# A change to a kernel

A Trainium2 kernel in raw Bass. Each change is traced through the code before it is run; then its result is given, and at the end why.

## The inputs

From the reference program:

~~~python
D_MODEL = 2048
BATCH = 1
SEQ = 256
DEPTH = 1
GLA_HEADS = 4
GLA_DK = 256
GLA_DV = 512
GLA_GATE_RANK = 16
GLA_GATE_TEMP = 16.0
GLA_CHUNK = 64
DSA_HEADS = 16
DSA_HEAD_DIM = 128
IDX_HEADS = 16
IDX_DIM = 64
DSA_TOPK = 256
DSA_QBLOCK = 128
MEM_LEN = 256
XATTN_HEADS = 4
XATTN_HEAD_DIM = D_MODEL // XATTN_HEADS
PEER_HEADS = 8
PEER_NKEYS = 128
PEER_NEXPERTS = PEER_NKEYS * PEER_NKEYS
PEER_KEY_DIM = 256
PEER_HALF = PEER_KEY_DIM // 2
PEER_TOPK = 16
PEER_BLOCK = 64
ROPE_THETA = 10000.0
RMS_EPS = 1e-6
IN_WIDTHS = (
    GLA_HEADS * GLA_DK,
    GLA_HEADS * GLA_DK,
    GLA_HEADS * GLA_DV,
    GLA_HEADS * GLA_DV,
    GLA_GATE_RANK,
    DSA_HEADS * DSA_HEAD_DIM,
    DSA_HEAD_DIM,
    DSA_HEAD_DIM,
    IDX_HEADS * IDX_DIM,
    IDX_DIM,
    IDX_HEADS,
    D_MODEL,
    D_MODEL,
)
IN_DIM = sum(IN_WIDTHS)
kernel_name = "hybrid_gla_dsa_peer_block"
_drawn_inputs = setup_inputs
def setup_inputs(seed: int = 0) -> dict:
    key = jax.random.key(seed)
    ks = jax.random.split(key, 24)
    f32 = jnp.float32
    D = D_MODEL
    L = DEPTH
    def nrm(k, shape, scale):
        return jax.random.normal(k, shape, f32) * scale
    def gain(k, shape):
        return 1.0 + 0.02 * jax.random.normal(k, shape, f32)
    return {
        "x": nrm(ks[0], (BATCH, SEQ, D), 1.0),
        "mem": nrm(ks[1], (BATCH, MEM_LEN, D), 1.0),
        "positions": jnp.broadcast_to(jnp.arange(SEQ, dtype=jnp.int32), (BATCH, SEQ)),
        "norm_mix_g": gain(ks[2], (L, D)),
        "w_in": nrm(ks[3], (L, D, IN_DIM), D ** -0.5),
        "gla_gate_w2": nrm(ks[4], (L, GLA_GATE_RANK, GLA_HEADS * GLA_DK), GLA_GATE_RANK ** -0.5),
        "gla_gate_b": nrm(ks[5], (L, GLA_HEADS * GLA_DK), 0.1),
        "gla_head_norm_g": gain(ks[6], (L, GLA_HEADS, GLA_DV)),
        "w_proj_gla": nrm(ks[7], (L, GLA_HEADS * GLA_DV, D), (GLA_HEADS * GLA_DV) ** -0.5),
        "w_proj_dsa": nrm(ks[8], (L, DSA_HEADS * DSA_HEAD_DIM, D), (DSA_HEADS * DSA_HEAD_DIM) ** -0.5),
        "w_out": nrm(ks[9], (L, D, D), D ** -0.5),
        "norm_x_g": gain(ks[10], (L, D)),
        "norm_mem_g": gain(ks[11], (L, D)),
        "w_xq": nrm(ks[12], (L, D, XATTN_HEADS * XATTN_HEAD_DIM), D ** -0.5),
        "w_xk": nrm(ks[13], (L, D, XATTN_HEADS * XATTN_HEAD_DIM), D ** -0.5),
        "w_xv": nrm(ks[14], (L, D, XATTN_HEADS * XATTN_HEAD_DIM), D ** -0.5),
        "w_xo": nrm(ks[15], (L, XATTN_HEADS * XATTN_HEAD_DIM, D), (XATTN_HEADS * XATTN_HEAD_DIM) ** -0.5),
        "norm_ffn_g": gain(ks[16], (L, D)),
        "peer_wq": nrm(ks[17], (L, D, PEER_HEADS * PEER_KEY_DIM), D ** -0.5),
        "peer_sub_keys": nrm(ks[18], (L, PEER_HEADS, 2, PEER_NKEYS, PEER_HALF), PEER_HALF ** -0.5),
        "peer_u": nrm(ks[19], (L, PEER_NEXPERTS, D), D ** -0.5),
        "peer_v": nrm(ks[20], (L, PEER_NEXPERTS, D), 0.5),
        "norm_final_g": gain(ks[21], (D,)),
    }
def setup_inputs(seed=0):
    import zlib
    import numpy as np
    out = dict(_drawn_inputs(seed))
    spreads = {}
    factors = {'gla_head_norm_g': 2.787,
     'norm_x_g': 4.819,
     'norm_mem_g': 3.886,
     'norm_final_g': 7.622,
     'norm_ffn_g': 5.867}
    for name, (base, spread) in spreads.items():
        noise = np.random.default_rng([zlib.crc32(name.encode()), seed]).standard_normal(out[name].shape)
        drawn = base * np.exp(spread * noise) if base else spread * noise
        out[name] = jnp.asarray(drawn.astype(out[name].dtype))
    for name, factor in factors.items():
        out[name] = (out[name] * factor).astype(out[name].dtype)
    return out
~~~

## The kernel

This version passes the check below. Parts that the changes do not touch are left out, as marked.

~~~python
from contextlib import ExitStack, contextmanager
import numpy as np
import concourse.bass as bass
from concourse import mybir
F32 = mybir.dt.float32
F32R = mybir.dt.float32r
I32 = mybir.dt.int32
U32 = mybir.dt.uint32
ALU = mybir.AluOpType
ACT = mybir.ActivationFunctionType
AX = mybir.AxisListType
P = 128
T = 256
TT = T // P
D = 2048
KT = D // P
CH = 256
UQ = 4
UK = KT // UQ
EPS = 1e-6
GLA_H, DK, DV, RANK = 4, 256, 512, 16
GATE_TEMP = 16.0
DSA_H, DH, IDX_H, IDX_D = 16, 128, 16, 64
TOPK = min(256, T // 4)
XH, XD = 4, D // 4
PEER_H, NKEYS, PTOP = 8, 128, 16
GROUPS = TT * PEER_H
RING = 8
BATCH = 4
VCOLS = D // 2
SPREAD = 16
COL = {}
_at = 0
for _name, _w in (("g_q", GLA_H * DK), ("g_k", GLA_H * DK), ("g_v", GLA_H * DV), ("g_r", GLA_H * DV), ("g_low", RANK),
                  ("d_q", DSA_H * DH), ("d_k", DH), ("d_v", DH), ("i_q", IDX_H * IDX_D), ("i_k", IDX_D), ("i_w", IDX_H),
                  ("gate_a", D), ("gate_b", D)):
    COL[_name] = _at
    _at += _w
IN_DIM = _at
IQ = 0
DQ = IQ + 2
GB = DQ + 4
GL = GB + 8
GA = GL + 12
XK = GA + 8
WO = XK + 4
XV = WO + 4
XQ = XV + 4
XO = XQ + 4
PQ = XO + 4
END = PQ + 4
LEVELS = (64, 32, 16, 8, 4, 2, 1)
C_IDENT = 0
C_MASK = P
C_COLS = C_MASK + P * len(LEVELS)
C_IOTA = C_COLS + 8
C_END = C_IOTA + NKEYS
INV_D, SGN_D, INV_I, SGN_I, EPSC = range(C_COLS, C_COLS + 5)
G_MIX, G_X, G_MEM, G_FFN, G_HEAD, G_BIAS, G_ROWS = 0, 16, 32, 48, 64, 80, 88
TWO_PI_1 = 6.28125
TWO_PI_2 = 0.00193500518798828125
TWO_PI_3 = 2 * np.pi - TWO_PI_1 - TWO_PI_2
ROUND = 1.5 * 2.0 ** 23
PI = 3.1415925
HIDDEN = -1.0e38
TAKEN = -3.0e38
NEG = -1.0e30
def constants():
    c = np.zeros((P, C_END), np.float32)
    c[:, C_IDENT:C_IDENT + P] = np.eye(P, dtype=np.float32)
    j, i = np.arange(P)[:, None], np.arange(P)[None, :]
    for n, m in enumerate(LEVELS):
        c[:, C_MASK + n * P:C_MASK + (n + 1) * P] = (j // (2 * m) == i // (2 * m)) & (j % (2 * m) < m) & (i % (2 * m) >= m)
# ... lines 74 to 79 left out
    c[:, C_IOTA:] = np.arange(NKEYS, dtype=np.float32)
    return c
class Chain:
    def __init__(self, eng, sem, apart):
        self.eng, self.sem, self.apart, self.base, self.n = eng, sem, apart, 0, 0
    def __call__(self, ins):
        ins.then_inc(self.sem, 1)
        self.n += 1
        self.apart(self.sem, self.base + self.n)
# ... lines 89 to 109 left out
def hybrid_block(nc, a):
    ctx = ExitStack()
    sems = {}
    def sem(name):
        if name not in sems:
            sems[name] = ctx.enter_context(nc.semaphore(name))
        return sems[name]
    base = (nc.sbuf_base + 63) // 64 * 64
    K = 1024
    def sb(name, shape, at, dt=F32):
        return nc.alloc_sbuf_tensor_at("b_" + name, [P] + list(shape), dt, offset=base + int(at))[:]
    RAW, HI, LO, ACTV, ATTN, HT, SCR, MRG, WRK, SML = (0, 32 * K, 48 * K, 64 * K, 96 * K, 128 * K, 144 * K, 160 * K,
# ... lines 122 to 177 left out
    sims = sb("sims", [GROUPS, 2, NKEYS], SCR)
    R = MRG + 4 * K
    sc = sb("sc", [2, NKEYS], R)
    sc2 = sb("sc2", [2, NKEYS], R + K)
    cand = sb("cand", [PTOP, PTOP], R + 2 * K)
    cand2 = sb("cand2", [PTOP, PTOP], R + 3 * K)
    u_ring = sb("u_ring", [RING, D], ACTV)
    spread = sb("spread", [T, NKEYS], RAW)
    row_hot = sb("row_hot", [RING, NKEYS], MRG)
    col_hot = sb("col_hot", [SPREAD, NKEYS], MRG + 8 * K)
    e_hi = sb("e_hi", [2, BATCH, T], MRG, F32R)
    e_lo = sb("e_lo", [2, BATCH, T], MRG + 8 * K, F32R)
    v_raw = sb("v_raw", [4, VCOLS], HT)
    v_hi = sb("v_hi", [2, VCOLS], SCR, F32R)
    v_lo = sb("v_lo", [2, VCOLS], SCR + 8 * K, F32R)
    gfin = sb("gfin", [D], HT)
    consts = sb("consts", [C_END], SML)
    s1 = SML + 4 * ((C_END + 7) // 8 * 8)
    ones = sb("ones", [T], s1)
    gains = sb("gains", [G_ROWS], s1 + K)
    g_low = sb("g_low", [T], s1 + K + 384)
    rstd = sb("rstd", [T], s1 + 2 * K + 384)
    masked = sb("masked", [TT, P], s1 + 3 * K + 384)
    sg = sb("sg", [2, 2, T], s1 + 4 * K + 384)
    gain_rows = sb("gain_rows", [P], s1 + 4 * K + 384)
    w2 = sb("w2", [GLA_H * DK], WRK + 11.5 * K)
    isel_all = sb("isel_all", [2, GROUPS * PTOP], s1 + 4 * K + 384)
    w_all = sb("w_all", [GROUPS * PTOP], s1 + 6 * K + 384)
    turned = sb("turned", [3, T], SML + 4 * C_MASK)
    onehot = sb("onehot", [PTOP, PTOP], s1)
    idx_all = sb("idx_all", [GROUPS * PTOP], s1 + K + 384, U32)
    gates_all = sb("gates_all", [GROUPS * PTOP], s1 + 2 * K + 384)
    s0 = s1 + 3 * K + 384
    tv = sb("tv", [2, PTOP], s0)
    ti = sb("ti", [2, PTOP], s0 + 128, U32)
    tif = sb("tif", [2, PTOP], s0 + 256)
    cv = sb("cv", [PTOP], s0 + 384)
    ci = sb("ci", [PTOP], s0 + 448, U32)
    cpart = sb("cpart", [2, PTOP], s0 + 512, U32)
    cpartf = sb("cpartf", [2, PTOP], s0 + 640)
    s2 = s1 + 8 * K + 384
    negmax = sb("negmax", [8], s2)
    psums = sb("psums", [8], s2 + 32)
    prec = sb("prec", [8], s2 + 64)
    gsum = sb("gsum", [8], s2 + 96)
    stat = sb("stat", [8], s2 + 128)
# ... lines 224 to 229 stand in the diff
    def const(n):
        return consts[:, n:n + 1]
    def mask(n):
        return consts[:, C_MASK + n * P:C_MASK + (n + 1) * P]
    bank = [nc.alloc_psum_tensor(f"bank{n}", [P, 512], F32)[:] for n in range(8)]
    proj = [bank[c].rearrange("p (n t) -> p n t", n=2) for c in range(2)]
    w_landed = [sem(f"w_landed{s}") for s in range(2 * UQ)]
    w_high = sem("w_high")
    w_split = sem("w_split")
    units_used = sem("units_used")
    bank_free = [sem(f"bank_free{c}") for c in range(2)]
    def unit(p, c, q=0):
        return 8 * p + 4 * c + q
    def halves(x, m):
        return x.rearrange("p a (n s m) -> p (a n) s m", s=2, m=m)
    def load_pair(sp, apart, p, sources):
        for c, (w, col) in enumerate(sources):
            rows = w.rearrange("(q k p) n -> q p k n", q=UQ, p=P)
            for q in range(UQ):
                apart(w_split, unit(p, c, q) - 2 * UQ + 1)
                sp.dma_start(raw[:, UQ * c + q], rows[q][:, :, bass.ds(col, CH)]).then_inc(w_landed[UQ * c + q], 16)
    def split_high(act, p, c):
        for q in range(UQ):
            act.wait_ge(w_landed[UQ * c + q], p * 16 + 16)
            wait(act, units_used, unit(p, c, q) - UQ + 1)
            act.activation(w_hi[:, q], raw[:, UQ * c + q], ACT.Copy).then_inc(w_high, 1)
    def split_low(dve, p, c):
        for q in range(UQ):
            dve.wait_ge(w_high, unit(p, c, q) + 1)
            dve.tensor_tensor(w_lo[:, q], raw[:, UQ * c + q], w_hi[:, q].bitcast(F32), ALU.subtract).then_inc(w_split, 1)
    def multiply(pe, p, c, hi, lo, tokens_out=False):
        wait(pe, bank_free[c], p)
        for q in range(UQ):
            pe.wait_ge(w_split, unit(p, c, q) + 1)
            for n in range(2):
                for k in range(UK):
                    kt = UK * q + k
                    for t, (x, w) in enumerate(((hi, w_hi), (lo, w_hi), (hi, w_lo))):
                        if tokens_out:
# ... lines 269 to 296 left out
    def squared(eng, tag, q):
# ... lines 298 to 300 left out
        elif q % 2:
# ... lines 302 to 342 left out
    TURNED = ("x", "mem")
    def turn_in(pe, tag, src, steps=range(8)):
        before = nth(TURNED, tag, 8)
        for j in steps:
            wait(pe, sem("copied_in"), before + j - 3 if j > 3 else 0)
# ... lines 348 to 352 left out
    def copy_in(act, tag, dst, steps=range(8)):
        before = nth(TURNED, tag, 8)
        for j in steps:
            act.wait_ge(sem("turned_in"), before + j + 1)
# ... lines 357 to 374 left out
    def _(sp):
        apart = Apart(sp, w_split)
        sp.dma_start(xN, a["x"][0].rearrange("(t p) d -> p t d", p=P)).then_inc(sem("x_landed"), 16)
        sp.wait_ge(sem("x_landed"), 16)
        for i in range(2):
            load_pair(sp, apart, IQ + i, [(w_in, COL["i_q"] + (2 * i + c) * CH) for c in range(2)])
        def stream(first, lo, hi, w, col=0):
            with sp.Fori(lo, hi) as i:
                load_pair(sp, apart, first + i, [(w, i * 2 * CH + col + c * CH) for c in range(2)])
        def gated(first, gate, w):
            with sp.Fori(0, 4) as i:
                load_pair(sp, apart, i * 2 + first, [(w_in, i * 2 * CH + COL[gate] + c * CH) for c in range(2)])
                load_pair(sp, apart, i * 2 + first + 1, [(w, i * 2 * CH + c * CH) for c in range(2)])
        stream(DQ, 0, 4, w_in, COL["d_q"])
        gated(GB, "gate_b", square("w_proj_dsa"))
        with sp.Fori(0, GLA_H) as h:
            load_pair(sp, apart, h * 3 + GL, [(w_in, h * DK + COL[n]) for n in ("g_q", "g_k")])
            load_pair(sp, apart, h * 3 + GL + 1, [(w_in, h * DV + COL["g_v"] + c * CH) for c in range(2)])
            load_pair(sp, apart, h * 3 + GL + 2, [(w_in, h * DV + COL["g_r"] + c * CH) for c in range(2)])
        gated(GA, "gate_a", square("w_proj_gla"))
        for first, name in ((XK, "w_xk"), (WO, "w_out"), (XV, "w_xv"), (XQ, "w_xq"), (XO, "w_xo"), (PQ, "peer_wq")):
            stream(first, 0, 4, square(name))
        sp.wait_ge(sem("dotted"), GROUPS * PTOP)
        v_rows = a["peer_v"][0]
        def load_values(b, first=False):
            for n in range(4 * BATCH):
                if not (first and n < 4):
                    apart(sem("v_split"), b * 4 * BATCH + (n - 3))
                rows = v_rows[bass.ds(b * 2 * BATCH * P + n // 2 * P, P)]
                sp.dma_start(v_raw[:, n % 4], rows[:, n % 2 * VCOLS:(n % 2 + 1) * VCOLS]).then_inc(v_landed[n % 4], 16)
        load_values(0, first=True)
        with sp.Fori(1, NKEYS // (2 * BATCH)) as b:
            load_values(b)
        sp.wait_ge(sem("v_split"), 2 * NKEYS - 2)
        sp.dma_start(gfin, a["norm_final_g"].partition_broadcast(P)).then_inc(sem("final_gain_landed"), 16)
        for t in range(TT):
            for n in range(4):
                sp.wait_ge(sem("out_ready"), 4 * t + n + 1)
                sp.dma_start(a["out"][0, t * P:(t + 1) * P, n * 512:(n + 1) * 512], hN[:, t, n * 512:(n + 1) * 512]
                             ).then_inc(sem("out_stored"), 16)
        sp.wait_ge(sem("out_stored"), 16 * TT * 4)
    @block.gpsimd
    def _(pool):
        apart = Apart(pool, sem("keep_ready"))
        def drop_hidden(out, in_, fill, done):
            pool.affine_select(out=out[:, 0:P], in_=in_[:, 0:P], compare_op=ALU.is_ge, fill=fill, base=0,
                               pattern=[[-1, P]], channel_multiplier=1)
            pool.affine_select(out=out[:, P:3 * P], in_=in_[:, P:3 * P], compare_op=ALU.is_ge, fill=fill, base=P,
                               pattern=[[-1, T]], channel_multiplier=1).then_inc(done, 1)
        pool.wait_ge(sem("idx_added"), IDX_H)
        drop_hidden(sel_work, score, HIDDEN, sem("hidden_dropped"))
        pool.wait_ge(sem("selected"), 1)
        drop_hidden(keep, score, 0.0, sem("keep_ready"))
        pool.wait_ge(sem("gla_operand"), GLA_H)
        pool.dma_start(memN, a["mem"][0].rearrange("(t p) d -> p t d", p=P)).then_inc(sem("mem_landed"), 16)
        pool.wait_ge(sem("cross_out"), XH)
        pool.dma_start(skN, a["peer_sub_keys"][0].rearrange("h s n d -> n (h s) d")).then_inc(sem("keys_landed"), 16)
        normed(pool, "h3")
        pool.wait_ge(sem("h_rows"), 8)
        for t in range(TT):
            pool.dma_start(xnN[:, t], a["norm_ffn_g"][0].partition_broadcast(P)).then_inc(sem("ffn_gain_landed"), 16)
        u_rows = a["peer_u"][0]
        def gather_rows(g, slot, early=False):
            pool.wait_ge(sem("routed"), g + 1)
            if not early:
                apart(sem("dotted"), g * PTOP + (1 - RING))
            pool.tensor_copy(stage_idx[:, slot], idx_all[:, bass.ds(g * PTOP, PTOP)]).then_inc(sem("idx_staged"), 1)
            apart(sem("idx_staged"), g + 1)
            for k in range(PTOP):
                if early and k == 0:
                    pool.wait_ge(units_used, unit(PQ, 0))
                if early and k == RING // 2:
                    pool.wait_ge(units_used, unit(END, 0))
                if not early or k >= RING:
                    apart(sem("dotted"), g * PTOP + (k - RING + 1))
                pool.indirect_dma_start(u_ring[:, k % RING], None, u_rows,
                                        bass.IndirectOffsetOnAxis(ap=stage_idx[:, slot, k:k + 1], axis=0)
                                        ).then_inc(u_landed[k % RING], 16)
# ... lines 453 to 463 stand in the diff
        with pool.Fori(1, 4) as i:
            for s in range(2):
                gather_rows(i * 2 + s, s)
        gather_rows(8, 0)
        mark_places(0)
        with pool.Fori(0, 3) as i:
            for s in range(2):
                gather_rows(i * 2 + (9 + s), 1 - s)
                mark_places(i * 2 + (1 + s))
        gather_rows(15, 1)
        mark_places(7)
        mark_places(8)
        with pool.Fori(9, GROUPS) as c:
            mark_places(c)
    @block.scalar
    def _(act):
        act.dma_start(consts, a["consts"]).then_inc(sem("consts_landed"), 16)
        for dst, src in ((gain_rows[G_MIX:G_X], a["norm_mix_g"][0].rearrange("(k p) -> k p", p=P)),
                         (gain_rows[G_X:G_MEM], a["norm_x_g"][0].rearrange("(k p) -> k p", p=P)),
                         (gain_rows[G_MEM:G_FFN], a["norm_mem_g"][0].rearrange("(k p) -> k p", p=P)),
                         (gain_rows[G_FFN:G_HEAD], a["norm_ffn_g"][0].rearrange("(k p) -> k p", p=P)),
                         (gain_rows[G_HEAD:G_BIAS], a["gla_head_norm_g"][0].rearrange("h (k p) -> (h k) p", p=P)),
                         (gain_rows[G_BIAS:G_ROWS], a["gla_gate_b"][0].rearrange("(k p) -> k p", p=P)),
                         (pos_i, a["positions"][0].partition_broadcast(P))):
            act.dma_start(dst, src).then_inc(sem("gains_landed"), 16)
        act.wait_ge(sem("x_landed"), 16)
        for dst, name, w in ((0, "i_k", IDX_D), (IDX_D, "i_k", IDX_D), (P, "d_k", DH), (2 * P, "d_v", DH), (3 * P, "i_w", IDX_H),
                             (3 * P + IDX_H, "g_low", RANK)):
            act.dma_start(small_w[:, :, dst:dst + w],
                          w_in[:, COL[name]:COL[name] + w].rearrange("(k p) n -> p k n", p=P)).then_inc(sem("small_landed"), 16)
        copy_in(act, "x", hT)
        act.wait_ge(sem("copied_in"), 8)
        squares(act, "x", hT, (0, 2))
        act.wait_ge(sem("gains_turned"), 1)
        act.activation(gains, bank[7][:, 0:G_ROWS], ACT.Copy).then_inc(sem("gains_ready"), 1)
        norm_root(act, "x")
        split_high(act, 0, 0)
        operand_high(act, "x", scr, act_hi)
        for n, tab in enumerate((sin_d, cos_d, sin_i, cos_i)):
            act.wait_ge(sem("angles"), n + 1)
            act.activation(tab, tab, ACT.Sin).then_inc(sem("tables"), 1)
        def swap_halves(src, w, done):
            for s in range(0, P, w):
                o = s ^ w
                ins = act.activation(swap[s:s + w, 0:src.shape[1]], src[o:o + w], ACT.Copy)
            ins.then_inc(done, 1)
        act.wait_ge(sem("small_done"), 5)
        operand_ready(act, "x")
        swap_halves(bank[2][:, 0:T].unsqueeze(1), IDX_D // 2, sem("small_swapped"))
        act.wait_ge(sem("small_roped"), 1)
        swap_halves(bank[3][:, 0:T].unsqueeze(1), DH // 2, sem("small_swapped"))
        act.activation(vdN, bank[4][:, 0:TT * DH].rearrange("p (t d) -> p t d", t=TT), ACT.Copy)
        act.activation(idx_w, bank[5][:, 0:TT * IDX_H].rearrange("p (t h) -> p t h", t=TT), ACT.Copy, scale=IDX_H ** -0.5)
        act.activation(g_low[0:RANK], bank[7][0:RANK, 0:T], ACT.Copy).then_inc(sem("small_copied"), 1)
        def index_relu(s):
            for h in range(4 * s, 4 * s + 4):
# ... lines 520 to 537 left out
        def dsa_high(j):
            for hh in range(2):
                act.wait_ge(sem("dsa_out"), j * 2 + hh + 1)
                act.activation(att_hi[:, bass.ds(j * 2 + hh, 1)], bank[6 + hh][:, 0:T].unsqueeze(1), ACT.Copy
# ... lines 542 to 567 left out
        def gate_step(first, gate_evac=sigmoid_gate):
            def step(i):
                evacuating(act, split_high, i * 2 + first, gate_evac)
                evacuating(act, split_high, i * 2 + first + 1, nothing)
# ... lines 572 to 585 left out
        def gla_head(h):
# ... lines 587 to 622 left out
            act.activation(att_hi[:, bass.ds(h * 4, 4)], onorm, ACT.Copy).then_inc(sem("gla_high"), 1)
# ... lines 624 to 650 left out
        def run(first, lo, hi, evac):
            over(act, lo, hi, lambda i: evacuating(act, split_high, i + first, evac))
        def keys_at(i, c):
            return kcT[:, bass.ds(i * 4 + 2 * c, 2)]
        def values_at(i, c):
            return vcN[:, :, bass.ds(i * 2 * CH + c * CH, CH)]
# ... lines 657 to 683 left out
        for h in range(XH):
            def evac(p, c, h=h):
# ... lines 686 to 693 left out
                elif h >= 1:
# ... lines 695 to 721 left out
        def peer_pair(p, i, last=False):
# ... lines 723 to 727 left out
            for c in range(2):
                act.wait_ge(sem("peer_scored"), i * 2 + c + 1)
                view = bank[2 + c].rearrange("p (s t n) -> p s t n", s=2, t=TT)
                for t in range(TT):
                    dst = sims[:, bass.ds(i * 2 + (t * PEER_H + c), 1)].rearrange("p g s n -> p (g s) n")
# ... lines 733 to 738 left out
        def spread_out(c):
            for m in range(SPREAD // 4):
                act.wait_ge(sem("token_spread"), c * SPREAD + 4 * m + 4)
                act.activation(spread[:, bass.ds(c * SPREAD + 4 * m, 4)], bank[m % 2].rearrange("p (t i) -> p t i", t=4),
                               ACT.Copy).then_inc(sem("spread_copied"), 1)
        def turned_tables(t):
            act.wait_ge(sem("tables_in_bank"), t + 1)
            act.activation(turned[:, :, t * P:(t + 1) * P], bank[0][:, 0:3 * P].rearrange("p (n t) -> p n t", n=3), ACT.Copy
# ... lines 747 to 751 left out
        def split_weights_high(b, slot):
            act.activation(e_hi[:, slot], spread[:, :, bass.ds(b * BATCH, BATCH)].rearrange("p t i -> p i t"), ACT.Copy
                           ).then_inc(sem("e_high"), 1)
        def values_high(b, first=False, last=False):
            for n in range(4 * BATCH):
                act.wait_ge(v_landed[n % 4], b * 64 + (n // 4 + 1) * 16)
                if not (first and n < 2):
                    act.wait_ge(sem("v_used"), b * 4 * BATCH + (n - 1))
                act.activation(v_hi[:, n % 2], v_raw[:, n % 4], ACT.Copy).then_inc(sem("v_high"), 1)
                if n % (2 * BATCH) == 3 and not (last and n > 4):
                    par = n // (2 * BATCH)
                    if not (first and par == 0):
# ... lines 764 to 792 left out
        values_high(0, first=True)
        with act.Fori(1, NKEYS // (2 * BATCH) - 1) as b:
            values_high(b)
        values_high(NKEYS // (2 * BATCH) - 1, last=True)
        for n in (0, 1, 4, 5, 2, 3, 6):
            act.wait_ge(sem("v_used"), 2 * NKEYS - 1 + n % 4 // 2)
# ... lines 799 to 803 left out
    def _(pe):
# ... lines 805 to 888 left out
        def gated(first, lo, hi):
            def step(i):
                for c in range(2):
                    multiply(pe, i * 2 + first, c, act_hi, act_lo)
                for c in range(2):
                    project(i * 2 + first + 1, c)
# ... lines 895 to 957 left out
        def run(first, lo, hi, hi_op, lo_op, tokens_out=False):
            def step(i):
                for c in range(2):
                    multiply(pe, i + first, c, hi_op, lo_op, tokens_out)
# ... lines 962 to 1007 left out
        run(XO, 0, 2, act_hi, act_lo)
        pe.wait_ge(sem("keys_landed"), 16)
        for g in range(2 * PEER_H):
            mm = pe.transpose(bank[2 + g // 4][:, (g % 4) * P:(g % 4 + 1) * P], skN[:, g], ident)
            if g % 4 == 3:
                mm.then_inc(sem("keys_turned"), 1)
        run(XO, 2, 4, act_hi, act_lo)
        pe.wait_ge(bank_free[1], PQ)
        pe.wait_ge(sem("keys_ready"), 4)
        def turn_rows(steps):
            for j in steps:
                if j >= 4:
                    pe.wait_ge(sem("h_rows"), j - 3)
                t = j // 4
                for k in range(4):
                    mm = pe.transpose(bank[2 + j % 4][:, k * P:(k + 1) * P], hT[:, (j % 4) * 4 + k, t * P:(t + 1) * P], ident)
                mm.then_inc(sem("rows_turned"), 1)
        turn_rows(range(4))
        norm_sums(pe, "h3")
        turn_rows(range(4, 8))
        operand_ready(pe, "h3")
        def peer_pair(i):
            for c in range(2):
                multiply(pe, i + PQ, c, att_hi, att_lo)
            for c in range(2):
                pe.wait_ge(bank_free[c], i + PQ + 1)
                wait(pe, sem("sims_ready"), i * 2 + c - 1)
                for s in range(2):
                    for t in range(TT):
                        o = (s * TT + t) * NKEYS
                        mm = pe.matmul(bank[2 + c][:, o:o + NKEYS], qp[:, c, s, t * P:(t + 1) * P],
                                       skT[:, bass.ds(i * 4 + 2 * c + s, 1)].rearrange("p g n -> p (g n)"), start=True, stop=True)
                mm.then_inc(sem("peer_scored"), 1)
        peer_pair(0)
        with pe.Fori(1, 4) as i:
            peer_pair(i)
        def turn_tables(t):
            pe.wait_ge(sem("weights_ready"), (t + 1) * PEER_H)
            wait(pe, sem("spread_copied"), t * P // 4)
            for n, src in enumerate((isel_all[:, 0], isel_all[:, 1], w_all)):
                mm = pe.transpose(bank[0][:, n * P:(n + 1) * P], src[:, t * P:(t + 1) * P], ident)
            mm.then_inc(sem("tables_in_bank"), 1)
            pe.wait_ge(sem("tables_turned"), t + 1)
        def spread_weights(c, first=False):
            for k in range(SPREAD):
                if k % 4 == 0 and not (first and k < 8):
                    pe.wait_ge(sem("spread_copied"), c * (SPREAD // 4) + (k // 4 - 1))
                pe.wait_ge(sem("places_ready"), c * SPREAD + k + 1)
                pe.wait_ge(sem("rows_ready"), c * SPREAD + k + 1)
                pe.matmul(bank[k // 4 % 2][:, k % 4 * P:(k % 4 + 1) * P], col_hot[:, k], row_hot[:, k % RING], start=True,
                          stop=True).then_inc(sem("token_spread"), 1)
        def seed(banks):
            for n in banks:
                pe.matmul(bank[n], ident, hN[:, n // 4, n % 4 * 512:(n % 4 + 1) * 512], start=True, stop=False,
                          skip_group_check=True)
        def values(b, last=False):
            for n in range(4 * BATCH):
                if n % (2 * BATCH) == 0:
                    pe.wait_ge(sem("e_split"), b * 2 + (n // (2 * BATCH) + 1))
                pe.wait_ge(sem("v_split"), b * 4 * BATCH + n + 1)
                slot, i, v = n // (2 * BATCH), n // 2 % BATCH, n % 2
                for t in range(TT):
                    for e, x in ((e_hi, v_hi), (e_lo, v_hi), (e_hi, v_lo)):
                        for m in range(2):
                            mm = pe.matmul(bank[4 * t + 2 * v + m], e[:, slot, i, t * P:(t + 1) * P],
                                           x[:, v, m * 512:(m + 1) * 512], start=False,
                                           stop=(last and n >= 4 * BATCH - 2 and x is v_lo), skip_group_check=True)
                mm.then_inc(sem("v_used"), 1)
        pe.wait_ge(sem("sims_ready"), PEER_H)
        seed(range(2, 8))
        turn_tables(0)
        spread_weights(0, first=True)
        with pe.Fori(1, 8) as c:
            spread_weights(c)
        turn_tables(1)
        with pe.Fori(8, GROUPS) as c:
            spread_weights(c)
        pe.wait_ge(sem("spread_copied"), T // 4)
        seed(range(2))
        with pe.Fori(0, NKEYS // (2 * BATCH) - 1) as b:
            values(b)
        values(NKEYS // (2 * BATCH) - 1, last=True)
    @block.vector
    def _(dve):
        link = Chain(dve, sem("vector_step"), Apart(dve, sem("ones_ready")))
        dve.memset(ones, 1.0).then_inc(sem("ones_ready"), 1)
        dve.wait_ge(sem("copied_in"), 8)
        squares(dve, "x", hT, (1, 3), on_activation=False)
        dve.wait_ge(sem("gains_ready"), 1)
        norm_scale(dve, link, "x", hT, G_MIX)
        operand_low(dve, "x", scr, act_hi, act_lo)
        split_low(dve, 0, 0)
        dve.wait_ge(sem("gains_landed"), 16 * 7)
        link(dve.tensor_copy(pos_f, pos_i))
        for inv, sin_t, cos_t in ((INV_D, sin_d, cos_d), (INV_I, sin_i, cos_i)):
            link(dve.tensor_scalar(angle, pos_f, const(inv), None, ALU.mult))
            for tab, shift in ((sin_t, 0.0), (cos_t, 0.25)):
                link(dve.tensor_scalar(turns, angle, 1.0 / (2 * np.pi), shift, ALU.mult, ALU.add))
                link(dve.tensor_scalar(turns, turns, ROUND, None, ALU.add))
                link(dve.tensor_scalar(turns, turns, ROUND, None, ALU.subtract))
                link(dve.scalar_tensor_tensor(out=tab, in0=turns, scalar=-TWO_PI_1, in1=angle, op0=ALU.mult, op1=ALU.add))
                link(dve.scalar_tensor_tensor(out=tab, in0=turns, scalar=-TWO_PI_2, in1=tab, op0=ALU.mult, op1=ALU.add))
                link(dve.scalar_tensor_tensor(out=tab, in0=turns, scalar=-TWO_PI_3, in1=tab, op0=ALU.mult, op1=ALU.add))
                link(dve.tensor_scalar(tab, tab, shift * 2 * np.pi, PI, ALU.add, ALU.min))
                dve.tensor_scalar(tab, tab, -PI, None, ALU.max).then_inc(sem("angles"), 1)
        dve.wait_ge(sem("tables"), 4)
        for tab, sgn in ((sin_d, SGN_D), (sin_i, SGN_I)):
            link(dve.tensor_scalar(tab, tab, const(sgn), None, ALU.mult))
        def rope(src, n, cos_t, sin_t, out, done, bank_done=None):
            wide = [P, n, T]
            ins = dve.tensor_tensor(rot[:, 0:n], src, cos_t.unsqueeze(1).broadcast_to(wide), ALU.mult)
            if bank_done is not None:
                ins.then_inc(bank_done, 1)
            link(dve.tensor_tensor(swap[:, 0:n], swap[:, 0:n], sin_t.unsqueeze(1).broadcast_to(wide), ALU.mult))
            dve.tensor_tensor(out, rot[:, 0:n], swap[:, 0:n], ALU.add).then_inc(done, 1)
        dve.wait_ge(sem("small_swapped"), 1)
        rope(bank[2][:, 0:T].unsqueeze(1), 1, cos_i, sin_i, kiT.unsqueeze(1), sem("small_roped"))
        dve.wait_ge(sem("small_swapped"), 2)
        rope(bank[3][:, 0:T].unsqueeze(1), 1, cos_d, sin_d, kdT.unsqueeze(1), sem("small_roped"))
        def index_add(s):
# ... lines 1128 to 1170 left out
        def dsa_low(j):
            for hh in range(2):
                dve.wait_ge(sem("dsa_high"), j * 2 + hh + 1)
                o = bass.ds(j * 2 + hh, 1)
                dve.tensor_tensor(att_lo[:, o], bank[6 + hh][:, 0:T].unsqueeze(1), att_hi[:, o].bitcast(F32), ALU.subtract
# ... lines 1176 to 1195 left out
        def branch_b(i):
            def merge_b(p, c):
                multiplied(dve, p, c)
                dve.tensor_tensor(merged[:, bass.ds(i * 4 + 2 * c, 2)], proj[c], sg[:, c], ALU.mult).then_inc(bank_free[c], 1)
# ... lines 1200 to 1228 left out
        def gla_head(h):
            def level_diff(lev):
                m = P >> lev
                blocks = "p a (n m) -> p (a n) m"
                c = cum[:, bass.ds(h * 2, 2)].rearrange(blocks, m=2 * m)
                dve.tensor_tensor(decay[lev % 2].rearrange(blocks, m=2 * m), c, c[:, :, m - 1:m].broadcast_to([P, T // m, 2 * m]),
# ... lines 1235 to 1247 left out
            def levels_added(lo, hi):
                for lev in range(lo, hi):
# ... lines 1250 to 1254 left out
                    m = (mask(lev - 1) if lev < 8 else ident).unsqueeze(1).broadcast_to([P, 2, P])
# ... lines 1256 to 1281 left out
            for e in range(4):
                ins = dve.scalar_tensor_tensor(out=onorm[:, e], in0=bank[6 + e // 2][:, (e % 2) * T:(e % 2 + 1) * T],
                                               scalar=gains[:, bass.ds(h * 4 + G_HEAD + e, 1)], in1=rstd, op0=ALU.mult,
# ... lines 1285 to 1289 left out
            o = bass.ds(h * 4, 4)
# ... lines 1291 to 1294 left out
        def branch_a(i):
            def merge_a(p, c):
                multiplied(dve, p, c)
                link(dve.tensor_tensor(sg[:, c], proj[c], sg[:, c], ALU.mult))
                m = merged[:, bass.ds(i * 4 + 2 * c, 2)]
# ... lines 1300 to 1310 left out
        def run(first, lo, hi, evac=None):
            def step(i):
                def add_residual(p, c):
                    multiplied(dve, p, c)
                    r = hT[:, bass.ds(i * 4 + 2 * c, 2)]
                    dve.tensor_tensor(r, r, proj[c], ALU.add).then_inc(bank_free[c], 1)
                evacuating(dve, split_low, i + first, evac or add_residual)
# ... lines 1318 to 1367 left out
                                           op0=ALU.mult, op1=ALU.mult)
        link(ins)
        def top16(values, indices, src, rest):
            link(dve.max(values[:, 0:8], src))
            link(dve.max_index(indices[:, 0:8], values[:, 0:8], src))
            link(dve.match_replace(rest, values[:, 0:8], src, TAKEN))
            link(dve.max(values[:, 8:16], rest))
            link(dve.max_index(indices[:, 8:16], values[:, 8:16], rest))
        wide = [P, PTOP, PTOP]
        def route(g):
            at = bass.ds(g * PTOP, PTOP)
            link(dve.tensor_copy(sc, sims[:, bass.ds(g, 1)].rearrange("p g s n -> p (g s) n")))
            for s in range(2):
                top16(tv[:, s], ti[:, s], sc[:, s], sc2[:, s])
            link(dve.tensor_copy(tif, ti))
            link(dve.tensor_tensor(cand, tv[:, 0].unsqueeze(2).broadcast_to(wide), tv[:, 1].unsqueeze(1).broadcast_to(wide),
                                   ALU.add))
            wait(dve, sem("gate_exped"), g)
            top16(cv, ci, cand.rearrange("p a b -> p (a b)"), cand2.rearrange("p a b -> p (a b)"))
            dve.tensor_scalar(stat[:, 4:5], cv[:, 0:1], -1.0, None, ALU.mult).then_inc(sem("cands_ready"), 1)
            link(dve.tensor_scalar(cpart[:, 0], ci, 4, None, ALU.logical_shift_right))
            link(dve.tensor_scalar(cpart[:, 1], ci, PTOP - 1, None, ALU.bitwise_and))
            link(dve.tensor_copy(cpartf, cpart))
            for s in range(2):
                iota = consts[:, C_IOTA:C_IOTA + PTOP].unsqueeze(1).broadcast_to(wide)
                link(dve.tensor_tensor(onehot, cpartf[:, s].unsqueeze(2).broadcast_to(wide), iota, ALU.is_equal))
                link(dve.tensor_tensor(onehot, onehot, tif[:, s].unsqueeze(1).broadcast_to(wide), ALU.mult))
                link(dve.tensor_reduce(isel_all[:, s, at], onehot, AX.X, ALU.add))
            dve.scalar_tensor_tensor(out=idx_all[:, at], in0=isel_all[:, 0, at], scalar=float(NKEYS), in1=isel_all[:, 1, at],
                                     op0=ALU.mult, op1=ALU.add).then_inc(sem("routed"), 1)
            dve.wait_ge(sem("gate_exped"), g + 1)
            link(dve.reciprocal(stat[:, 5:6], stat[:, 5:6]))
            link(dve.tensor_scalar(gates_all[:, at], egate, stat[:, 5:6], None, ALU.mult))
        def dot_rows(g, t):
            for k in range(PTOP):
                dve.wait_ge(u_landed[k % RING], g * 32 + (k // RING + 1) * 16)
                u = u_ring[:, k % RING]
                dve.tensor_tensor_reduce(u, u, xnN[:, t], 1.0, 0.0, ALU.mult, ALU.add, dots[:, k:k + 1]
                                         ).then_inc(sem("dotted"), 1)
        def weigh(g):
            at = bass.ds(g * PTOP, PTOP)
            dve.wait_ge(sem("gelu_ready"), g + 1)
            dve.tensor_tensor(w_all[:, at], gelu, gates_all[:, at], ALU.mult).then_inc(sem("weights_ready"), 1)
        def mark_rows(c):
            if isinstance(c, int) and c % PEER_H == 0:
                dve.wait_ge(sem("tables_turned"), c // PEER_H + 1)
            for k in range(SPREAD):
                if not isinstance(c, int) or c > 0 or k >= RING:
                    dve.wait_ge(sem("token_spread"), c * SPREAD + (k + 1 - RING))
                token = bass.ds(c * SPREAD + k, 1)
                dve.tensor_scalar(row_hot[:, k % RING], consts[:, C_IOTA:], turned[:, 0, token], turned[:, 2, token],
                                  ALU.is_equal, ALU.mult).then_inc(sem("rows_ready"), 1)
        def split_weights_low(b, slot):
            dve.wait_ge(sem("e_high"), b + 1)
            dve.tensor_tensor(e_lo[:, slot], spread[:, :, bass.ds(b * BATCH, BATCH)].rearrange("p t i -> p i t"),
                              e_hi[:, slot].bitcast(F32), ALU.subtract).then_inc(sem("e_split"), 1)
        def values_low(b, last=False):
            for n in range(4 * BATCH):
                dve.wait_ge(sem("v_high"), b * 4 * BATCH + n + 1)
                dve.tensor_tensor(v_lo[:, n % 2], v_raw[:, n % 4], v_hi[:, n % 2].bitcast(F32), ALU.subtract
                                  ).then_inc(sem("v_split"), 1)
                if n % (2 * BATCH) == 3 and not (last and n > 4):
                    par = n // (2 * BATCH)
                    split_weights_low(b * 2 + (par + 1), 1 - par)
        run(PQ, 0, 2, nothing)
        dve.wait_ge(sem("sims_ready"), 1)
        route(0)
        run(PQ, 2, 3, nothing)
        dve.wait_ge(sem("sims_ready"), 2)
        route(1)
        evacuating(dve, split_low, PQ + 3, nothing, last=True)
        dve.wait_ge(sem("sims_ready"), PEER_H)
        dot_rows(0, 0)
        route(2)
        weigh(0)
        with link.loop(1, 8, ROUTE_PER) as g:
            dot_rows(g, 0)
            route(g + 2)
            weigh(g)
        dot_rows(8, 1)
        route(10)
        weigh(8)
        mark_rows(0)
        with link.loop(9, 14, ROUTE_PER) as g:
            dot_rows(g, 1)
            route(g + 2)
            weigh(g)
            mark_rows(g - 8)
        for g in (14, 15):
            dot_rows(g, 1)
            weigh(g)
            mark_rows(g - 8)
        mark_rows(8)
        with dve.Fori(9, GROUPS) as c:
            mark_rows(c)
        split_weights_low(0, 0)
        with dve.Fori(0, NKEYS // (2 * BATCH) - 1) as b:
            values_low(b)
        values_low(NKEYS // (2 * BATCH) - 1, last=True)
        dve.wait_ge(sem("v_used"), 2 * NKEYS)
        link(dve.tensor_copy(hN[:, 1, 3 * 512:], bank[7]))
        link(dve.tensor_tensor_reduce(hN[:, 1, 3 * 512:], hN[:, 1, 3 * 512:], hN[:, 1, 3 * 512:], 1.0, 0.0, ALU.mult, ALU.add,
                                      gsum[:, 7:8]))
        dve.wait_ge(sem("out_squares"), 1)
        dve.tensor_reduce(stat[:, 6:8], gsum.rearrange("p (t n) -> p t n", t=TT), AX.X, ALU.add).then_inc(sem("out_summed"), 1)
        dve.wait_ge(sem("out_root"), 1)
        link(dve.reciprocal(stat[:, 0:2], stat[:, 6:8]))
        dve.wait_ge(sem("final_gain_landed"), 16)
        for t in range(TT):
            for n in range(4):
                c = slice(n * 512, (n + 1) * 512)
                dve.scalar_tensor_tensor(out=hN[:, t, c], in0=bank[4 * t + n], scalar=stat[:, t:t + 1], in1=gfin[:, c],
                                         op0=ALU.mult, op1=ALU.mult).then_inc(sem("out_ready"), 1)
    ctx.close()
DSA_PER = 14
GLA_PER = 8
ROUTE_PER = 29
_INS = ['x', 'mem', 'positions', 'norm_mix_g', 'w_in', 'gla_gate_w2', 'gla_gate_b', 'gla_head_norm_g', 'w_proj_gla',
        'w_proj_dsa', 'w_out', 'norm_x_g', 'norm_mem_g', 'w_xq', 'w_xk', 'w_xv', 'w_xo', 'norm_ffn_g', 'peer_wq',
        'peer_sub_keys', 'peer_u', 'peer_v', 'norm_final_g']
def kernel(**inputs):
    import concourse.bacc as bacc
    from concourse.bass_utils import run_bass_kernel_spmd
    nc = bacc.Bacc("TRN2", target_bir_lowering=False, num_devices=1)
    arrays = {f"in_{n}": np.ascontiguousarray(inputs[n]) for n in _INS}
    arrays["in_consts"] = constants()
    args = {n[3:]: nc.dram_tensor(n, v.shape, mybir.dt.from_np(v.dtype), kind="ExternalInput").ap() for n, v in arrays.items()}
    args["out"] = nc.dram_tensor("out_0", (1, T, D), F32, kind="ExternalOutput").ap()
    hybrid_block(nc, args)
    r = run_bass_kernel_spmd(nc, [arrays], core_ids=[0])
    return r.results[0]["out_0"]
~~~

## The check

Each version is built for the chip and then run in the instruction-level simulator with its race detector on. The run must end, and the outputs must be finite and agree with the reference within bounds. A version can fail by a data race, a semaphore race, a deadlock, NaN or inf, wrong values, a read of memory that it has not written, or a refusal by the build. The simulator fills memory that was never written with NaN and refuses most reads of bytes that still belong to an earlier tile.

## Change 1, to the kernel above

~~~diff
--- before.py
+++ after.py
@@ -224,6 +224,7 @@
     egate = sb("egate", [PTOP], s2 + 160)
     dots = sb("dots", [PTOP], s2 + 224)
     gelu = sb("gelu", [PTOP], s2 + 288)
+    stage_place = sb("stage_place", [SPREAD], s2 + 352)
     stage_idx = sb("stage_idx", [4, PTOP], s2 + 416, U32)
     assert base + s2 + 672 <= nc.sbuf_usable_end
     ident = consts[:, C_IDENT:C_IDENT + P]
@@ -453,11 +454,13 @@
         def mark_places(c):
             if isinstance(c, int) and c % PEER_H == 0:
                 pool.wait_ge(sem("tables_turned"), c // PEER_H + 1)
+            pool.tensor_copy(stage_place, turned[:, 1, bass.ds(c * SPREAD, SPREAD)]).then_inc(sem("place_staged"), 1)
+            apart(sem("place_staged"), c + 1)
             for k in range(SPREAD):
                 if not isinstance(c, int) or c > 0:
-                    pool.wait_ge(sem("token_spread"), c * SPREAD + (k + 1 - SPREAD))
-                pool.tensor_scalar(col_hot[:, k], consts[:, C_IOTA:], turned[:, 1, bass.ds(c * SPREAD + k, 1)], None,
-                                   ALU.is_equal).then_inc(sem("places_ready"), 1)
+                    apart(sem("token_spread"), c * SPREAD + (k + 1 - SPREAD))
+                pool.tensor_scalar(col_hot[:, k], consts[:, C_IOTA:], stage_place[:, k:k + 1], None, ALU.is_equal
+                                   ).then_inc(sem("places_ready"), 1)
         gather_rows(0, 0, early=True)
         pool.wait_ge(sem("sims_ready"), PEER_H)
         gather_rows(1, 1)
~~~

### Trace

1. Hunks.
- Hunk 1 adds SBUF tensor `stage_place`, [128, 16] fp32, at `s2 + 352`.
- Hunk 2 changes `mark_places(c)` on GpSimd. It adds a copy of `turned[:, 1, c*16 : c*16+16]` into `stage_place`, which increments the new semaphore `place_staged`, followed by `apart(place_staged, c + 1)`. The `token_spread` wait goes through `apart` instead of `pool.wait_ge`. The `tensor_scalar` takes its pointer scalar from `stage_place[:, k:k + 1]`.

2. Space. `gelu` covers s2+288 to s2+352, `stage_place` is 16 × 4 = 64 bytes, s2+352 to s2+416, and `stage_idx` starts at s2+416. The new tensor fills a gap exactly, and the assert on `s2 + 672` is unchanged. Other tensors over that gap would be in left-out lines.

3. Operands. Source and destination are fp32 SBUF, both [128, 16]; GpSimd touches no PSUM. The pointer scalar is [128, 1] fp32 at a static, 4-byte aligned offset. The copy's source uses a register offset inside loops, the same form as `idx_all[:, bass.ds(g * PTOP, PTOP)]` in `gather_rows`. The last call, c = 15, reads columns 240 to 255 of T = 256, in bounds.

4. Is `turned` written before the copy reads it? The call order is c = 0, loop 1 to 6, 7, 8, loop 9 to 15. `pool.wait_ge(sem("tables_turned"), c // PEER_H + 1)` precedes the copy at c = 0 (value 1, columns 0 to 127) and at c = 8 (value 2, columns 128 to 255). Calls 1 to 7 read columns 16 to 127, calls 9 to 15 read 144 to 255. Each follows the matching wait. The increment of `tables_turned` is in left-out lines 747 to 751.

5. Copy then read of `stage_place`. `place_staged` is incremented once per call, in order c = 0 to 15, so after call c's copy it stands at c + 1: 1 at c = 0, 8 at c = 7, 16 at c = 15. `apart(sem("place_staged"), c + 1)` is met only by that copy. The body of `Apart` is left out; its printed uses pass a semaphore and a value to wait for. Read-after-write closes here.

6. The converted `token_spread` wait. The value is 16(c − 1) + k + 1: c = 1 gives 1 to 16, c = 8 gives 113 to 128, c = 15 gives 225 to 240. PE increments once per matmul, and matmul (c − 1, k) is number 16(c − 1) + k + 1, the previous reader of `col_hot[:, k]`. It needs only `places_ready` from call c − 1 and `rows_ready`, so no new cycle forms. The values match the old waits.

7. The single buffer: does call c's copy overwrite `stage_place` while call c − 1's sixteen `tensor_scalar` reads are unfinished? The readers increment `places_ready`, which only PE waits on among the printed lines. The `token_spread` waits come after the copy in `mark_places`. In call c − 1 the highest wait is 16(c − 1), covering the readers of call c − 2 only. The Trainium skill, "GPSIMD Engine Reference", states that an instruction's completion gates only what waits on its semaphore and does not hold back the next Pool instruction. So ordering has to come from whatever stands between the calls.

8. Pairs with a gather between: 0→1 through 5→6, and 6→7 via `gather_rows(15, 1)`. These wait on `routed`, `dotted`, `idx_staged`. Between c = 0 and c = 1, `gather_rows(9)` waits `dotted` up to 9·16 + 15 − 7 = 152, reached in `dot_rows(9)` after `mark_rows(0)`, which waited `token_spread` up to 8 only. That proves readers k = 0 to 7 of call 0 finished. `apart(idx_staged, g + 1)` waits on a later Pool copy, which may cover the rest, since each core takes its own partitions in turn. These pairs are doubtful, not decisive.

9. Pair 7→8: `tables_turned` ≥ 2 follows `turn_tables(1)`, which waits `spread_copied` ≥ 32, hence `token_spread` ≥ 128 and `places_ready` ≥ 128. All readers of call 7 are complete; closed.

10. Pair 8→9: `mark_places(8)` ends with the `tensor_scalar` reading `stage_place[:, 15:16]`. The loop `Fori(9, GROUPS)` starts with c a register, so the `isinstance` wait is skipped, and the next engine instruction is the copy writing all 16 columns. No wait on `places_ready` ≥ 144 or `token_spread` ≥ 144 lies between. Pairs 9→10 up to 14→15 repeat this on every trip. The write and the preceding read touch the same bytes with no semaphore ordering them.

11. Weighing. Space, operands, initial writes and semaphore counts close. The remaining fault is the write-after-read on `stage_place`: possible from pair 0→1, and with no intervening wait at all from 8→9 onward. The uncertainty is whether program order on one engine is accepted for a write after a read, since each core handles the same partitions in both instructions. The forecast is a data race on `stage_place` between the copy and the previous call's reads.

Verdict before the run: it fails with a data race (chance of passing: 42 in 100).

### Result

The version failed with a data race.

~~~text
RaceCondition: Single-core race (core 0)
WRITE(b_stage_place_154) without proper synchronization with prior op READ(b_stage_place_154) which is Pool instruction #424, but this WRITE is only synchronized with Pool instructions through #423.
Prior Instruction I-2813 :  PL TensorScalarPtr wait:S[token_spread]>=113 out=[dt.float32@b_col_hot_117_set:[[2048, 128], [1, 128]]] in=[dt.float32@b_consts_124_set+1032:[[1160, 128], [1, 128]], dt.float32@b_stage_place_154_set:[[16, 128], [1, 1]]] op0=AluOpType.is_equal reverse0=False op1=AluOpType.bypass reverse1=False apply_transpose=False is_tensor_scalar_addr=False is_scalar_tensor_tensor=False is_tensor_tensor_scan=False negate_second_output=False  update:S[places_ready]++1
Current Instruction I-2849 :  PL TensorCopy out=[dt.float32@b_stage_place_154_set:[[16, 128], [1, 16]]] in=[dt.float32@b_turned_135_set:R[Pool_tmp_2856][[768, 128], [1, 16]]]  update:S[place_staged]++1
~~~

## Trying a fix

Steps 7 and 10 found this. `token_spread` >= 113 is 16·7 + 0 + 1, so #424 is call 8's reader k = 0, and #423, the last synchronized instruction, is call 8's copy. The register-offset `TensorCopy` is call 9's. The copy must first wait for `places_ready` to reach `c * SPREAD`, in every later call.

~~~diff
--- before.py
+++ after.py
@@ -455,4 +455,6 @@
             if isinstance(c, int) and c % PEER_H == 0:
                 pool.wait_ge(sem("tables_turned"), c // PEER_H + 1)
+            if not isinstance(c, int) or c > 0:
+                apart(sem("places_ready"), c * SPREAD)
             pool.tensor_copy(stage_place, turned[:, 1, bass.ds(c * SPREAD, SPREAD)]).then_inc(sem("place_staged"), 1)
             apart(sem("place_staged"), c + 1)
~~~

Each call adds sixteen increments to `places_ready`, so `c * SPREAD` counts exactly the readers before call c: 16 at c = 1, 144 at c = 9, 240 at c = 15. Later increments follow the wait on Pool, so none can race with it. The counted readers need only earlier matmuls, so no cycle forms, and no space is added. `Apart` already takes register values in `gather_rows`; its left-out body and a second hidden fault are the remaining risks. Chance of passing: 88 in 100.

The patched version passed the check.

The run confirms that waiting for `places_ready` to reach `c * SPREAD` closes the race and that no second fault hid behind it; the patched version was not run on a chip. It adds the order that the checker found missing and keeps the whole change, but gives up any overlap of a refill with the previous call's readers. That #423 is call 8's copy is likely, not shown. "need only earlier matmuls" leaves out the readers' `place_staged` wait and the `tables_turned` waits.

## Why change 1 failed

The rule that the result bears out: the checker does not take program order as ordering a Pool compute write over bytes that an earlier Pool compute instruction reads; a semaphore wait or an explicit drain orders it after that read. Before the change this order was not needed, since each `tensor_scalar` read `turned` directly and `mark_places` refilled no staging buffer.

Likely only the checker objects: both accesses start at partition 0 and span 128, and the Trainium skill, "GPSIMD Engine Reference", has each core start the next instruction after finishing its share, placing the hazard between different cores. The added wait is therefore likely needed by the check alone.

The trace in hindsight. Step 10 decided it, naming pair 8→9; the message reports call 8's first reader (column 0), where the step quoted its last.

Step 6 is false in "needs only `places_ready` from call c − 1 and `rows_ready`": `spread_weights` also waits on `spread_copied` at k % 4 == 0, except k < 8 of the first call.

The result settles step 11's doubt: the checker does not accept Pool program order for a write after a read. Step 8's pairs ran earlier unreported, likely covered by the `idx_staged` wait; the patched version guards them with `places_ready` too. Steps 2, 4, 5 and 9 rested on left-out lines (other tensors, `Apart`, the `tables_turned` increment).

To carry over. When a change adds a single staging buffer that GpSimd refills on each call, check for every consecutive pair of calls, loop trips included, that semaphore waits, direct or through a chain, or an explicit drain order the refill after all the previous call's readers.
